# A change to a kernel

A Trainium2 kernel in raw Bass. Each change is traced through the code before it is run; then its result is given, and at the end why.

## The inputs

From the reference program:

~~~python
D_MODEL = 2048
BATCH = 1
SEQ = 256
DEPTH = 2
HEAD_DIM = 64
EPS = 1e-6
NEG = -1e30
A_WIDTH = D_MODEL // 2
A_BLOCKS = 16
A_BLOCK = A_WIDTH // A_BLOCKS
CONV_WIDTH = 4
RG_C = 8.0
B_HEADS = (D_MODEL // 2) // HEAD_DIM
B_WIDTH = B_HEADS * HEAD_DIM
DILATION_PAIRS = ((128, 1), (512, 4), (2048, 16))
EVEN_IN = 2 * A_WIDTH + 3 * B_WIDTH
EVEN_MIX = A_WIDTH + B_WIDTH
C_HEADS = D_MODEL // (2 * HEAD_DIM)
C_QK = HEAD_DIM
C_V = 2 * HEAD_DIM
ODD_IN = C_HEADS * (4 * C_QK + C_V)
ODD_MIX = C_HEADS * C_V
Q_BLOCK = 128
ROPE_THETA = 500000.0
ROT_DIM = HEAD_DIM // 4
D_FF = -(-8 * D_MODEL // (3 * 256)) * 256
N_EVEN = (DEPTH + 1) // 2
N_ODD = DEPTH // 2
kernel_name = "hybrid_rglru_dilated_diffattn_encoder"
~~~

The reference program's inputs, by name, type and shape:

~~~text
x: float32 [1, 256, 2048]
norm_mix_pre: float32 [2, 2048]
norm_mix_post: float32 [2, 2048]
norm_ffn_pre: float32 [2, 2048]
norm_ffn_post: float32 [2, 2048]
ev_w_in: float32 [1, 2048, 5120]
ev_conv_w: float32 [1, 4, 1024]
ev_conv_b: float32 [1, 1024]
ev_w_r: float32 [1, 2, 16, 64, 64]
ev_b_r: float32 [1, 2, 1024]
ev_w_i: float32 [1, 2, 16, 64, 64]
ev_b_i: float32 [1, 2, 1024]
ev_lam: float32 [1, 2, 1024]
ev_w_out: float32 [1, 2048, 2048]
od_w_in: float32 [1, 2048, 6144]
od_lam_q1: float32 [1, 64]
od_lam_k1: float32 [1, 64]
od_lam_q2: float32 [1, 64]
od_lam_k2: float32 [1, 64]
od_subln: float32 [1, 128]
od_w_out: float32 [1, 2048, 2048]
ffn_w_gate: float32 [2, 2048, 5632]
ffn_w_up: float32 [2, 2048, 5632]
ffn_w_down: float32 [2, 5632, 2048]
~~~

## The kernel

This version passes the check below. Parts that the changes do not touch are left out, as marked.

~~~python
import math
from contextlib import ExitStack
import numpy as np
import concourse.bass as bass
from concourse import mybir
F32 = mybir.dt.float32
F32R = mybir.dt.float32r
BF16 = mybir.dt.bfloat16
ALU = mybir.AluOpType
ACT = mybir.ActivationFunctionType
AX = mybir.AxisListType
P = 128
T = 256
NT = T // P
D = 2048
KC = 512
# ... lines 17 to 19 left out
NEG = -1e30
HD = 64
SCALE = HD ** -0.5
ROT = HD // 4
# ... lines 24 to 28 left out
CV = 2 * HD
# ... lines 30 to 40 left out
RG_X = 6
KEYS_SLOT = ((20, 31), (6, 12))
XP = T + CONV - 1
# ... lines 44 to 48 left out
    def __init__(self, kind, b=0, layer=None, slot=None, passes=(0, 3), src=None, what=None, g=0, t=0, c=0, i=0,
                 n=0, u=0, s=0, head=0, head_free=0, v_group=0, evac=None):
        self.kind, self.b, self.layer = kind, b, layer
# ... lines 52 to 61 left out
        self.u, self.n, self.first, self.last, self.layer = u, n, first, last, layer
# ... lines 63 to 67 left out
ENTRIES = ("P1B", "P1A", "d0", "P5A", "d1", "P5B", "P6A", "P6B", "P3B",
# ... lines 69 to 95 left out
        self.layer, self.j, self.index, self.first = layer, j, index, j == 0
# ... lines 97 to 103 left out
        h = 2 * len(DOWNS) * self.index + 2 * DOWNS.index(f"d{j}") + t
        return h % BANKS, h // BANKS
def drains(index, k):
    return (2 * len(DOWNS) * (index + 1) + BANKS - 1 - k) // BANKS
def loads_of(body):
    return FIRST_LOADS[len(EARLY):] if body.first else LOADS
class Part:
    def __init__(self, layer=0, tasks=None, bodies=None, tail=None):
        self.layer, self.tasks, self.bodies, self.tail = layer, tasks, bodies, tail
class Tail:
    def __init__(self, e, m):
        self.e, self.m = e, m
def ahead(u, lead):
    return u + 1 + min(lead, 1 + max(u, 0) // 2)
class Plan:
    def __init__(self):
        self.u = self.n = self.e = self.m = self.heads = self.ropes = 0
        self.stats = self.squares = self.updates = self.xm = 0
        self.y_gains, self.y_counts = {"pool": 0, "dve": 0}, {}
# ... lines 123 to 129 stand in the diff
        self.u += 1
        return Slot(self.u - 1, kg, n, first, last, w, **where)
def mixer_slots(plan, layer):
    slots, evacs, b = [], {}, 2 * layer
    def unit(w, kg, cb, region, first, last):
        slots.append(plan.slot(w, kg, plan.n, first, last, cb=cb, region=region, layer=layer))
        plan.n += last
    if layer == 0:
        order = ([("xr", g, 2 + g) for g in range(2)] + [("gate", g, g) for g in range(2)]
                 + [(w, g, 4 + 2 * i + g) for g in range(2) for i, w in enumerate("qkv")])
        groups, w_in, w_out = 2, "ev_in", "ev_out"
    else:
        columns = {"q": 0, "k": 4, "v": 8}
        order = [(w, g, columns[w] + g) for g in range(4) for w in ("qkv" if g else "qvk")]
        groups, w_in, w_out = 4, "od_in", "od_out"
    def put(slot, front=False, **what):
        task = Task(layer=layer, b=b, **what)
        slots[slot].post.insert(0, task) if front else slots[slot].post.append(task)
        return task
    for kg in range(NC):
# ... lines 150 to 152 left out
    for i, (what, g, cb) in enumerate(order):
# ... lines 154 to 156 left out
            for kg in range(NC):
                unit(w_in, kg, cb, "h", kg == 0, kg == NC - 1)
            s = len(slots) - 1
        head_free = plan.heads + HEADS_OF_GROUP * (g - 1) if g >= 2 else 0
        evacs[what, g] = put(s, kind="evac", what=what, g=g, n=slots[s].n, u=slots[s].u, s=s, head_free=head_free)
        if what in ("q", "k"):
            evacs[what, g].rope = plan.ropes
            plan.ropes += NT
    n_in = len(slots)
    for kg in range(NC):
        for cb in range(NC):
            unit(w_out, kg, cb, "y", True, True)
    for (what, g), evac in evacs.items():
        if what != "v":
            for t in range(NT):
                if (what, g) == ("xr", 0):
                    slots[evac.s + 1].mid.append(Task("T", b, layer, src=what, g=g, t=t, evac=evac))
                else:
                    put(evac.s + 1 + (what in ("q", "k")), kind="T", src=what, g=g, t=t, evac=evac)
    starts = [evacs["v", g].s + 1 + 2 * (layer == 0 and g == 0) for g in range(groups)]
# ... lines 177 to 183 stand in the diff
                    task = put(s, kind=kind, g=g, i=i, n=plan.heads + HEADS_OF_GROUP * g + i, v_group=evacs["v", g].n)
                    if kind == "pt" and layer == 1:
                        slots[s].early.append(Task("difference", n=task.n))
    for g, start in enumerate(starts):
        kg = g + 2 if layer == 0 else g
        last_head = plan.heads + HEADS_OF_GROUP * (g + 1) - 1
        if layer == 1:
            put(start + HEADS_OF_GROUP + 1, kind="heads", g=g)
            slots[start + HEADS_OF_GROUP + 2].early.append(Task("heads_scale", g=g))
        for t in range(NT):
            s = n_in if kg == 2 else start + HEADS_OF_GROUP + 2
            if layer == 1 and g < groups - 1:
                s += 1
            task = Task("T", b, layer, src="tok", g=kg, t=t, head=last_head)
            slots[s].post.insert(t if kg == 2 else len(slots[s].post), task)
    plan.heads += HEADS_OF_GROUP * groups
    if layer == 0:
        slot_of = [(12, 17, 21, 25)[i // 2] + 2 * (i % 2) for i in range(AT)]
        for i, s in enumerate(slot_of):
            put(RG_FIRST + i, kind="rg_conv", i=i)
# ... lines 204 to 218 left out
        put(s, kind="zero_keys", i=i)
# ... lines 220 to 256 left out
def boundary_tasks(b):
    return (lambda c, t: Task("update", b, c=c, t=t), lambda c, t: Task("T", b, src="x", g=c, t=t),
# ... lines 259 to 270 left out
        return next(i for i, task in enumerate(tasks) if task.kind == kind and task.u == u)
# ... lines 272 to 279 left out
def boundary(b, before, after):
    update, turn, square = boundary_tasks(b)
    add, y_square, rms_y, y_gain = y_tasks(b)
    s0, s1, s2, s3 = before
    a0, a1, a2, a3, a4, a5 = after
    u = s0.u
    tasks = half(s0, 0, [hi(u + 3)]) + half(s0, 1) + half(s1, 0, [lo(u + 2)], [hi(u + 4), add(s0, 1)])
    tasks += half(s1, 1, [], [lo(u + 3)]) + [add(s1, 0), y_square(s1, 0), hi(u + 5), add(s0, 0)] + half(s2, 0)
    tasks += [y_gain(1, 0, "dve"), lo(u + 4), add(s2, 0)] + half(s3, 0, [y_square(s0, 0)], [y_gain(0, 0, "dve")])
    tasks += [y_square(s2, 0), add(s3, 0), y_square(s3, 0), y_gain(2, 0), rms_y(0)] + half(s2, 1, [], [add(s1, 1)])
    tasks += [y_square(s0, 1), update(0, 0), add(s2, 1), hi(u + 6), lo(u + 5)]
# ... lines 291 to 303 left out
def last_boundary(b, before):
    update, turn, square = boundary_tasks(b)
    add, y_square, rms_y, y_gain = y_tasks(b)
    s0, s1, s2, s3 = before
    u = s0.u
    tasks = half(s0, 0) + [hi(u + 3), lo(u + 2)] + half(s1, 0) + [add(s0, 0), y_square(s0, 0), y_gain(0, 0)]
    tasks += half(s2, 0) + [add(s1, 0), y_square(s1, 0), y_gain(1, 0)] + half(s0, 1)
    tasks += [add(s2, 0), y_square(s2, 0), y_gain(2, 0), lo(u + 3), add(s0, 1), y_square(s0, 1), y_gain(0, 1)]
# ... lines 312 to 318 left out
def with_early_loads(tasks, body):
    ready = max(i for i, task in enumerate(tasks)
                if task.kind == "y_gain" and task.what == "pool" or task.kind == "T" and task.g == 1 and task.t == 1)
    early = [Task("early_load", src=body, what=name) for name in EARLY[:2]]
    return tasks[:ready + 1] + early + tasks[ready + 1:]
def number(plan, tasks):
    for task in tasks:
        if task.kind == "T":
            task.e = plan.e
            plan.e += 1
            if task.src != "x":
                plan.read["tok" if task.src == "tok" else "stage", task.t] = task.e
            key = {"x": ("x", task.b), "tok": ("y", task.layer)}.get(task.src, (task.src, task.layer))
            plan.ready[(*key, task.g, task.t)] = task.e
            plan.source[(*key, task.g, task.t)] = task
            if task.src == "tok":
                task.m = plan.m
                plan.m += 1
            if task.src == "x":
# ... lines 338 to 343 stand in the diff
            plan.pt[task.n] = task.e
        elif task.kind in ("rms_x", "rms_y"):
            task.stat, task.sq = plan.stats, plan.squares
            plan.stat[task.kind, task.b, task.t] = plan.stats
            plan.stats += 1
        elif task.kind in ("square", "y_square"):
            task.sq, task.update = plan.squares, plan.update.get((task.b, task.c, task.t))
            task.stat = plan.stat.get(("rms_x", task.b - 1, 0))
            plan.squares += 1
            if task.kind == "y_square":
                plan.squared[task.b, task.slot.cb, task.t] = plan.squares
        elif task.kind == "y_gain":
            task.sq, task.gained = plan.squared[task.b, task.c, task.t], plan.y_gains[task.what]
            plan.y_gained[task.b, task.c, task.t] = task.what, plan.y_gains[task.what]
            plan.y_gains[task.what] += 1
            plan.y_counts[task.b] = dict(plan.y_gains)
        if task.kind in ("evac", "silu"):
            task.stat = plan.stat["rms_x", task.b, 0]
        if task.kind == "update":
# ... lines 363 to 367 left out
        if task.kind in ("evac", "update", "pv", "s", "silu", "gate_up"):
            task.tok_free = [plan.read.get(("tok", t)) for t in range(NT)]
            task.stage_free = [plan.read.get(("stage", t)) for t in range(NT)]
        if task.kind == "s":
            task.prev_pt = plan.pt.get(task.n - 1)
# ... lines 373 to 385 left out
def make_plan():
    plan, before = Plan(), None
    for layer in range(2):
        slots = mixer_slots(plan, layer)
        plan.heads_of.append(plan.heads)
# ... lines 391 to 398 left out
        bodies = [Body(layer, j, plan.bodies + j, plan.u + len(ENTRIES) * j, 0, 0, n_gate)
                  for j in range(NF - 1)]
        for body, after in zip(bodies, bodies[1:]):
            body.next, after.prev = after, body
        plan.head_units.append([slot.u for slot in head])
        plan.last_ups.append(head[-1].u)
        plan.bodies += NF - 1
        plan.last_body.append(plan.bodies - 1)
# ... lines 407 to 410 left out
        tasks = (start + run(slots[n_start:-NC]) + with_early_loads(boundary(2 * layer + 1, slots[-NC:], head[:-2]), bodies[0]) + head_end(head[-2:], bodies[0]))
# ... lines 412 to 415 left out
        turns = [task for task in tasks if task.kind == "T" and task.src == "x" and task.b == b]
        plan.x_read.append((max(task.sq for task in tasks if task.kind == "square" and task.b == b) + 1,
                            max(task.e for task in turns) + 1))
        for task in turns:
            if task.g >= 2:
                plan.wholes[task.e] = len(plan.wholes) + 1
        plan.parts.append(Part(layer, tasks=tasks))
        for j in range(NF - 1):
            body = bodies[j]
# ... lines 425 to 427 left out
        plan.parts.append(Part(layer, bodies=bodies, tail=Tail(plan.e, plan.m)))
# ... lines 429 to 433 left out
        before = [plan.slot("down", 0, plan.n - NC + cb, True, True, cb=cb, region="y", layer=layer) for cb in range(NC)]
# ... lines 435 to 439 left out
    plan.parts.append(Part(tasks=tasks))
# ... lines 441 to 445 left out
def place_loads(plan):
# ... lines 447 to 450 left out
        plan.place[key] = Place(buf, count[buf], [wait[:2] for wait in free[buf]])
# ... lines 452 to 465 left out
    for part in plan.parts:
        for task in part.tasks or ():
# ... lines 468 to 471 left out
        for t in range(NT if part.bodies else 0):
            free[SPILLED + t] = ((("spill", t), part.layer, part.bodies[0].base - 1),)
        for body in part.bodies or ():
# ... lines 475 to 478 left out
        if part.bodies:
            for buf in (POST_GAIN, SPILLED, SPILLED + 1):
                plan.after[part.layer, buf] = [wait[:2] for wait in free[buf]]
def trunk(nc, x, norm_mix_pre, norm_mix_post, norm_ffn_pre, norm_ffn_post,
# ... lines 483 to 485 left out
    plan = make_plan()
# ... lines 487 to 490 left out
    with ExitStack() as ctx:
        def sb(name, shape, dt=F32):
            return ctx.enter_context(nc.sbuf_tensor(name, shape, dt))
        def sem(name):
            return ctx.enter_context(nc.semaphore(name))
# ... lines 496 to 500 left out
        h_hi = sb("h_hi", [P, D // P, T], F32R)
        h_lo = sb("h_lo", [P, D // P, T], F32R)
        y_hi = sb("y_hi", [P, 2 * KT, T], F32R)
        y_lo = sb("y_lo", [P, 2 * KT, T], F32R)
        tok = sb("tok", [P, NT, KC])
        stage = sb("stage", [P, NT, KC])
        with ExitStack() as attention:
            vb = [attention.enter_context(nc.sbuf_tensor(f"vb{i}", [P, NT, KC], F32)) for i in range(2)]
            kz = attention.enter_context(nc.sbuf_tensor("kz", [P, KT, 2, T], F32))
# ... lines 510 to 512 left out
        queries = sb("queries", [P, 2, KT, T])
        prob = sb("prob", [P, 2, T])
        probT = sb("probT", [P, 2, T])
        packed = probT[:, 0, 0:P]
        logc = sb("logc", [P, NT, T])
# ... lines 518 to 522 left out
        rot = sb("rot", [P, 2, KC // HD, ROT])
# ... lines 524 to 528 left out
        rgx = sb("rgx", [P, (RG_X - 2) * T])
# ... lines 530 to 534 left out
        left_hi = {"S1A": y_hi[:, KT:2 * KT, 0:P], "S2A": y_hi[:, KT:2 * KT, P:T], "S3B": h_hi[:, 0:KT, P:T], "S4B": h_hi[:, 2 * KT:3 * KT, P:T]}
        left_lo = {"S1A": y_lo[:, KT:2 * KT, 0:P], "S2A": y_lo[:, KT:2 * KT, P:T], "S3B": h_lo[:, 0:KT, P:T], "S4B": h_lo[:, 2 * KT:3 * KT, P:T]}
# ... lines 537 to 539 left out
        spare = [prob[:, :, :].rearrange("p a b -> p (a b)"), probT[:, :, :].rearrange("p a b -> p (a b)"), rgx[:, 0:KC], rgx[:, KC:2 * KC]]
# ... lines 541 to 545 left out
        rg_x = [gq[:, 1024 + T * i:1024 + T * (i + 1)] for i in range(2)]
        rg_x += [rgx[:, T * i:T * (i + 1)] for i in range(RG_X - 2)]
        rg_h = gq[:, 1536:2048].rearrange("p (d t) -> p d t", d=2)
        flat = yacc[:, :, :].rearrange("p t d -> p (t d)")
        halves = [flat[:, 2048 + 512 * i:2560 + 512 * i] for i in range(4)]
        for flat_buf in (qT[1][:, :, :].rearrange("p k t -> p (k t)"), kz_flat[:, KT * T:2 * KT * T]):
            halves += [flat_buf[:, 0:512], flat_buf[:, 512:1024]]
        halves = [part.rearrange("p (d t) -> p d t", d=2) for part in halves]
        rg_r, rg_i, rg_a, rg_t = [[halves[i], halves[4 + i]] for i in range(4)]
        xT = flat.rearrange("p (k t) -> p k t", k=D // P)
        geluT = flat[:, 0:AT * T].rearrange("p (i t) -> p i t", i=AT)
        ss_y, ss_x = small[:, 0:8].rearrange("p (t c) -> p t c", t=2), small[:, 8:16].rearrange("p (t c) -> p t c", t=2)
        var_y, var_x, rstd_y, rstd_x = small[:, 16:18], small[:, 18:20], small[:, 20:22], small[:, 22:24]
        mx, nmx = small[:, 24:26], small[:, 26:28]
        den = [small[:, 28 + 2 * i:30 + 2 * i] for i in range(2)]
        rden = small[:, 32:34]
        nlam, lam_e, lam_s = small[:, 34:35], small[:, 36:38], small[:, 38:40]
        sub_ss, sub_var, sub_r = small[:, 40:48], small[:, 48:56], small[:, 56:64]
        minus_half = small[:, 64:72]
# ... lines 565 to 572 stand in the diff
        xT_in = [None] + [sem(f"xT_in{c}") for c in range(1, NC)]
        x0_hi = sem("x0_hi")
        xT_hi = sem("xT_hi")
        xT_lo = sem("xT_lo")
        first_hi = sem("first_hi")
        first_lo = sem("first_lo")
        hi_done = sem("hi_done")
        lo_done = sem("lo_done")
        half_done = sem("half_done")
        unit_done = sem("unit_done")
        acc_free = [[sem(f"acc_free{i}{t}") for t in range(NT)] for i in range(2)]
        tp_done = sem("tp_done")
        tp_free = [sem(f"tp_free{i}") for i in range(2)]
        t_hi = sem("t_hi")
        x_in = [sem(f"x_in{c}") for c in range(NC)]
        ident_in = sem("ident_in")
        par_in = sem("par_in")
        gain_in = sem("gain_in")
        pre_in = sem("pre_in")
# ... lines 592 to 603 left out
        s_done = sem("s_done")
        max_part = sem("max_part")
        nmx_done = sem("nmx_done")
        s_free = sem("s_free")
        exp_done = sem("exp_done")
# ... lines 609 to 617 left out
        o_done = sem("o_done")
# ... lines 619 to 649 left out
        corner, upper = [bank[:, :, :].rearrange("p a b -> p (a b)") for bank in (sc, pv)]
# ... lines 651 to 657 left out
        block = ctx.enter_context(nc.Block())
# ... lines 659 to 678 left out
        def region_of(task):
            t = task.t
            if task.src == "x" or task.g >= 2:
                kt = KT * (task.g if task.src == "x" else task.g - 2)
                return [b[:, kt:kt + KT, t * P:(t + 1) * P] for b in (h_hi, h_lo)]
            return [b[:, KT * task.g:KT * (task.g + 1), t * P:(t + 1) * P] for b in (y_hi, y_lo)]
        def input_tile(e, k):
            bank = tp[e % 2] if k < KT // 2 else (sc, pv)[e % 2][:, :, :].rearrange("p a (b c) -> p (a b) c", b=2)
            return bank[:, k, :]
        @block.sync
        def _(sp):
# ... lines 690 to 718 left out
            def input_chunk(c):
                cols = slice(c * KC, (c + 1) * KC)
                sp.dma_start(xs[:, :, cols], x_rows[:, :, cols]).then_inc(x_in[c], 16)
            def input_T(c):
                tiles = slice(c * KT, (c + 1) * KT)
                sp.dma_start(xT[:, tiles, :], x_T.rearrange("(k p) t -> p k t", p=P)[:, tiles, :]).then_inc(xT_in[c], 16)
            def load_parameters():
# ... lines 726 to 731 left out
                for i, src in enumerate((od_lam_q1, od_lam_k1, od_lam_q2, od_lam_k2)):
                    sp.dma_start(lqk[:, HD * i:HD * (i + 1)], src[0].partition_broadcast(P)).then_inc(par_in, 16)
# ... lines 734 to 736 left out
            def recurrence_weights(i):
                for j, w in enumerate((ev_w_r, ev_w_i)):
                    for half in range(2):
                        p0 = HD * half
                        sp.dma_start(rg_w[i % 2][p0:p0 + HD, 2 * j:2 * j + 2, p0:p0 + HD],
# ... lines 742 to 752 left out
            def block_load(body, name):
                cols, rows = slice((body.j + 1) * KC, (body.j + 2) * KC), slice(body.j * KC, (body.j + 1) * KC)
                k = int(name[1])
                if name[0] == "d":
                    src = weights["down"][body.layer][rows, k * KC:(k + 1) * KC]
# ... lines 758 to 760 left out
            def load_slot(slot):
                block = NF - 1 if slot.w == "down" else slot.kg
                rows = slice(block * KC, (block + 1) * KC)
                src = weights[slot.w][slot.layer][rows, slot.cb * KC:(slot.cb + 1) * KC]
# ... lines 765 to 772 left out
            def task_of(task):
# ... lines 774 to 800 left out
                elif task.kind == "store":
                    cols = slice(task.c * KC, (task.c + task.n) * KC)
                    sp.wait_ge(upd_done, plan.update[4, task.c + task.n - 1, task.t] + 1)
                    sp.dma_start(out_rows[:, task.t, cols], xs[:, task.t, cols]).then_inc(stored, 16)
            for part in plan.parts:
# ... lines 806 to 809 left out
                for body in part.bodies:
# ... lines 811 to 814 left out
        def _(act):
            def tile_hi(kt):
                act.activation(h_hi[:, kt, :], xT[:, kt, :], ACT.Copy, scale=pre[:, 0, kt:kt + 1]).then_inc(xT_hi, 1)
# ... lines 818 to 827 left out
            def chunk_hi(c):
                act.wait_ge(xT_in[c], 16)
                for kt in range(c * KT, (c + 1) * KT):
                    tile_hi(kt)
# ... lines 832 to 860 left out
            def evac(task):
                slot, n = task.n % 2, task.n
                for t in range(NT):
# ... lines 864 to 866 left out
                    if task.what == "v":
                        if task.head_free:
                            act.wait_ge(o_done, task.head_free)
# ... lines 870 to 875 left out
                    act.activation(dst, acc[slot][t][:, :], func, scale=rstd_x[:, t:t + 1]).then_inc(acc_free[slot][t], 1)
            def input_hi(task):
                act.wait_ge(tp_done, task.e + 1)
                dst = region_of(task)[0]
                for k in range(KT):
                    kt = KT * task.g + k
                    act.activation(dst[:, k, :], input_tile(task.e, k), ACT.Copy,
                                   scale=pre[:, task.b, kt:kt + 1]).then_inc(x_hi, 1)
                    if k % 2 and task.e in plan.wholes:
                        for j in (k - 1, k):
                            kt = KT * task.g + j
                            ins = act.activation(yacc[:, task.t, kt * P:(kt + 1) * P], input_tile(task.e, j), ACT.Copy,
                                                 scale=pre[:, task.b, kt:kt + 1])
                        ins.then_inc(whole_done, 1)
            def transposed(task):
# ... lines 891 to 902 left out
                else:
                    if task.evac.head_free:
                        act.wait_ge(o_done, task.evac.head_free)
# ... lines 906 to 909 left out
                        return
                    dst = qT[task.g % 2][:, :, t0:t0 + P]
                act.activation(dst, tp[task.e % 2][:, :, :], ACT.Copy).then_inc(tp_free[task.e % 2], 1)
            def keys_transposed(task):
                t0, src = task.t * P, tp[task.e % 2]
                act.wait_ge(keys_zero, 2 * task.layer + min(task.g, 1) + 1)
                for m in range(2):
                    rows = slice(HD * m, HD * (m + 1))
                    ins = act.activation(keys[task.g % 2][rows, :, m, t0:t0 + P], src[rows, :, :], ACT.Copy)
                ins.then_inc(tp_free[task.e % 2], 1)
            def softmax(task):
                n = task.n
                act.wait_ge(nmx_done, n + 1)
                if n >= 2:
                    act.wait_ge(o_done, n - 1)
                if task.layer == 0:
                    for t in range(NT):
                        ins = act.activation(prob[:, t, :], prob[:, t, :], ACT.Exp, scale=SCALE, bias=nmx[:, t:t + 1],
                                             accum_out=den[n % 2][:, t:t + 1])
                    ins.then_inc(exp_done, 1)
# ... lines 930 to 936 stand in the diff
                n = task.n
                act.wait_ge(tp_done, task.e + 1)
                if n:
                    act.wait_ge(pv_done, n)
                flat_tp = tp[task.e % 2][:, :, :].rearrange("p a b -> p (a b)")
                flat_pt = probT[:, :, :].rearrange("p a b -> p (a b)")
                cols = 2 * T if task.layer == 0 else T
                act.activation(flat_pt[:, 0:cols], flat_tp[:, 0:cols], ACT.Copy).then_inc(tp_free[task.e % 2], 1)
            def values(task):
                if task.layer == 1:
                    hd, t = task.i // 2, task.i % 2
                    act.wait_ge(o_done, task.n + 1)
                    if task.n > 16:
                        act.wait_ge(sub_sq, task.n - 16)
                    if task.i == 0 and task.g:
                        act.wait_ge(sub_var_done, task.g)
                    act.activation(probT[:, 1, 0:CV], tok[:, t, hd * CV:(hd + 1) * CV], ACT.Square,
                                   accum_out=sub_ss[:, task.i:task.i + 1]).then_inc(sub_sq, 1)
            def parameters(i):
                if i == 0:
                    act.wait_ge(par_T, 1)
                    act.activation(par[:, :], sc[:, :, :].rearrange("p a b -> p (a b)")[:, 0:PAR], ACT.Copy).then_inc(par_sb, 1)
                elif i == 1:
                    act.wait_ge(prep_v, 1)
                    act.activation(poly[:, 0, :], poly[:, 1, :], ACT.Exp, scale=-1.0).then_inc(prep_a, 1)
                    act.wait_ge(prep_v, 4)
                    act.activation(lam_e, lam_s, ACT.Exp).then_inc(prep_a, 1)
            def gates(i):
# ... lines 965 to 970 left out
                for d in range(2):
                    col = AT * d + i
                    act.activation(r[:, d, :], sc[:, d, :], ACT.Tanh, scale=0.5, bias=par[:, C_BR + col:C_BR + col + 1]).then_inc(rg_act, 1)
                    act.activation(gate_i[:, d, :], pv[:, d, :], ACT.Tanh, scale=0.5, bias=par[:, C_BI + col:C_BI + col + 1]).then_inc(rg_act, 1)
                act.wait_ge(rg_act, RG_ACT * i + 4)
                for d in range(2):
                    col = AT * d + i
                    act.activation(a[:, d, :], r[:, d, :], ACT.Exp, scale=hc[:, 1, col:col + 1], bias=hc[:, 1, col:col + 1]).then_inc(rg_act, 1)
                    act.activation(tanh[:, d, :], r[:, d, :], ACT.Tanh, scale=hc[:, 0, col:col + 1], bias=hc[:, 0, col:col + 1]).then_inc(rg_act, 1)
# ... lines 980 to 986 left out
            def task_of(task):
                if task.kind == "T":
# ... lines 989 to 1008 left out
                elif task.kind == "pt":
                    prob_transposed(task)
                elif task.kind == "pv":
# ... lines 1012 to 1018 left out
            def silu(n, u, free):
                for t in range(NT):
                    wait_product(act, u, t)
                    free(t)
                    act.activation(stage[:, t, :], acc[n % 2][t][:, :], ACT.Silu, scale=rstd_x[:, t:t + 1]).then_inc(acc_free[n % 2][t], 1)
# ... lines 1024 to 1026 left out
            def left_high(name, layer):
# ... lines 1028 to 1030 left out
                act.activation(left_hi[name], spare_of[name].rearrange("p (k c) -> p k c", k=KT), ACT.Copy,
                               scale=-1.0 if name[:2] == "S2" else 1.0).then_inc(left_hi_done, 1)
# ... lines 1033 to 1051 left out
            def silu_part(body, t):
# ... lines 1053 to 1057 left out
                act.activation(stage[:, t, :], corner if t else gate_low, ACT.Silu, scale=rstd_x[:, t:t + 1]).then_inc(silu_done[t], 1)
# ... lines 1059 to 1166 left out
            for part in plan.parts:
# ... lines 1168 to 1171 left out
                first_block(part.bodies[0])
                for body in part.bodies[1:]:
                    block(body)
                unload(part.bodies[-1], 2, 0)
                unload(part.bodies[-1], 2, 1)
# ... lines 1177 to 1179 left out
        def _(pe):
            def warm_up():
                pe.wait_ge(zero_done, 2)
                for _ in range(WARM_UP):
                    pe.matmul(acc[1][1][:, 0:T], gq[:, 0:P], gq[:, 0:T], start=True, stop=True)
            def tile_unit(slot):
                u, n = slot.u, slot.n
                for k in range(KT):
                    for j, (a, w) in enumerate(((1, w_hi[u]), (1, w_lo[u]), (0, w_hi[u]))):
# ... lines 1189 to 1192 left out
                        kt = KT * slot.kg + k
                        if u % 2 == 0 and j == 0:
                            pe.wait_ge(*((xT_hi, kt) if kt else (x0_hi, 1)))
                        if u % 2 == 0 and j == 2:
                            pe.wait_ge(xT_lo, kt + 1)
                        for t in range(NT):
                            mm = pe.matmul(acc[n][t][:, :], operand(slot.lhs, a, k, t), w[:, k, :],
                                           start=slot.first and k == 0 and j == 0, stop=False)
                            if k == KT - 1 and j == 2:
                                mm.then_inc(unit_done if t else half_done, 1)
            def product(u, n, lhs, first, last, t, passes=(0, 3), high=None, low=None):
                hi_tile, lo_tile = w_hi[u % HI], w_lo[u % LO]
                for j in range(*passes):
# ... lines 1206 to 1216 left out
                    for k in range(KT):
                        mm = pe.matmul(acc[n % 2][t][:, :], operand(lhs, a, k, t), w[:, k, :],
                                       start=first and k == 0 and j == 0, stop=last and k == KT - 1 and j == 2)
                if passes[1] == 3:
                    mm.then_inc(unit_done if t else half_done, 1)
            def single(u, bank, a_hi, a_lo, start, stop, continues):
                hi_tile, lo_tile = w_hi[u % HI], w_lo[u % LO]
                pe.wait_ge(hi_done, u + 1)
                for j, (a, w) in enumerate(((a_hi, hi_tile), (a_hi, lo_tile), (a_lo, hi_tile))):
                    if j == 1:
                        pe.wait_ge(lo_done, u + 1)
                    for k in range(KT):
                        mm = pe.matmul(bank, a[:, k, :], w[:, k, :], start=start and k == 0 and j == 0, stop=stop and k == KT - 1 and j == 2,
                                       skip_group_check=continues)
                        if k == 0 and j == 0:
                            mm.then_inc(half_done, 1)
                mm.then_inc(unit_done, 1)
            def rows(kg, t):
                return [b[:, kg * KT:(kg + 1) * KT, t * P:(t + 1) * P] for b in (h_hi, h_lo)]
            def transposes(e, pieces):
                if e >= 2:
                    pe.wait_ge(tp_free[e % 2], e // 2)
                for dst, src in pieces:
                    ins = pe.transpose(dst, src, ident[:, :])
                ins.then_inc(tp_done, 1)
            def quarter(e, src, t):
                return [(tp[e % 2][:, k, :], src[:, t, k * P:(k + 1) * P]) for k in range(KT)]
            def task_of(task):
# ... lines 1245 to 1263 left out
                elif task.kind == "T":
# ... lines 1265 to 1269 left out
                    elif task.src == "tok":
                        if task.layer == 0:
                            pe.wait_ge(o_done, task.head + 1)
# ... lines 1273 to 1287 left out
                elif task.kind == "par" and task.i == 0:
                    pe.wait_ge(ident_in, 16)
                    pe.wait_ge(par_in, 16 * 12)
                    pe.transpose(sc[:, :, :].rearrange("p a b -> p (a b)")[:, 0:PAR], packed[0:PAR, :], ident[0:PAR, 0:PAR]).then_inc(par_T, 1)
                elif task.kind == "rg_gates":
                    i = task.i
                    pe.wait_ge(conv_done, i + 1)
                    pe.wait_ge(rgw_in[i % 2], 64 * (i // 2 + 1))
                    if i == 0:
                        pe.wait_ge(par_sb, 1)
                    else:
                        pe.wait_ge(rg_act, RG_ACT * (i - 1) + 4)
                    for j, bank in enumerate((sc, pv)):
                        for d in range(2):
                            mm = pe.matmul(bank[:, d, :], rg_w[i % 2][:, 2 * j + d, :], rg_x[i % RG_X], start=True, stop=True)
                    mm.then_inc(gates_done, 1)
                elif task.kind == "s0":
                    n = task.n
                    if n > 16:
                        pe.wait_ge(exp_done, n)
                    elif n:
# ... lines 1309 to 1314 stand in the diff
                                wait_event(pe, plan.ready[src, task.layer, task.g, t])
                    q, k, kt = qT[task.g % 2], keys[task.g % 2], task.i // 2
                    if task.layer == 0:
                        for t in range(NT):
                            mm = pe.matmul(sc[:, t, :], q[:, kt, t * P:(t + 1) * P], k[:, kt, task.i % 2, :],
# ... lines 1320 to 1327 stand in the diff
                        pe.wait_ge(exp_done, task.n + 1)
                        flat_tp = tp[task.e % 2][:, :, :].rearrange("p a b -> p (a b)")
                        transposes(task.e, [(flat_tp[:, j * T + t * P:j * T + (t + 1) * P], prob[:, t, j * P:(j + 1) * P])
                                            for j in range(2) for t in range(NT)])
                    else:
                        pe.wait_ge(att_done, task.n - 16 + 1)
                        transposes(task.e, [(tp[task.e % 2][:, j, :], prob[:, 0, j * P:(j + 1) * P]) for j in range(2)])
                elif task.kind == "pv":
                    n = task.n
# ... lines 1337 to 1342 stand in the diff
                    v = vb[task.g % 2]
                    if task.layer == 0:
                        for t in range(NT):
                            for j in range(2):
                                mm = pe.matmul(pv[:, 0, t * HD:(t + 1) * HD], probT[:, j, t * P:(t + 1) * P],
                                               v[:, j, task.i * HD:(task.i + 1) * HD], start=j == 0, stop=j == 1)
                    else:
                        flat_pt, hd = probT[:, 0, :], task.i // 2
                        for j in range(2):
                            mm = pe.matmul(pv[:, 0, 0:CV], flat_pt[:, j * P:(j + 1) * P], v[:, j, hd * CV:(hd + 1) * CV],
                                           start=j == 0, stop=j == 1)
                    mm.then_inc(pv_done, 1)
            warm_up()
            for part in plan.parts:
                if part.tasks:
                    for task in part.tasks:
                        task_of(task)
                    continue
                def down_operand(e, t, ready):
                    pe.wait_ge(*ready)
                    transposes(e + t, quarter(e + t, tok, t))
                def quarter_product(body, name):
# ... lines 1365 to 1367 left out
                    if name[:2] == "P1":
# ... lines 1369 to 1372 left out
                        bank, a, start = corner, rows(first, 0), opens
                    elif name[:2] == "P2":
                        if opens:
                            pe.wait_ge(copied["P1"], body.index + 1)
                        bank, a, start = gate_low, rows(second, 0), False
# ... lines 1378 to 1385 left out
                    elif name[:2] == "P4":
                        if opens:
                            pe.wait_ge(copied["P7"], body.index + 1)
                        bank, a, start = corner, rows(second, 1), False
# ... lines 1390 to 1402 left out
                def down(body, j):
                    u = body.u[f"d{j}"]
                    hi_tile, lo_tile = w_hi[u % HI], w_lo[u % LO]
                    for t in range(NT):
# ... lines 1407 to 1415 left out
                        for i, (a, w) in enumerate(((y_hi, hi_tile), (y_hi, lo_tile), (y_lo, hi_tile))):
# ... lines 1417 to 1420 left out
                            for kt in range(KT):
                                mm = pe.matmul(down_banks[k], a[:, kt, t * P:(t + 1) * P], w[:, kt, :],
                                               start=body.first and i == 0 and kt == 0, stop=i == 2 and kt == KT - 1,
                                               skip_group_check=not body.first)
                        mm.then_inc(unit_done if t else half_done, 1)
# ... lines 1426 to 1472 left out
                first_block(part.bodies[0])
                for body in part.bodies[1:]:
                    block(body)
                for t in range(NT):
                    down_operand(part.tail.e, t, (tok_ready[t], part.bodies[-1].index + 1))
        @block.vector
        def _(dve):
            def tile_lo(kt):
                dve.wait_ge(*((xT_hi, kt) if kt else (x0_hi, 1)))
                dve.scalar_tensor_tensor(h_lo[:, kt, :], xT[:, kt, :], pre[:, 0, kt:kt + 1], h_hi[:, kt, :].bitcast(F32),
# ... lines 1483 to 1494 left out
            def chunk_lo(c):
                for kt in range(c * KT, (c + 1) * KT):
                    tile_lo(kt)
# ... lines 1498 to 1516 left out
            def left_total(name, layer):
# ... lines 1518 to 1543 left out
                if name[:2] == "S1":
                    ins = dve.tensor_tensor(s1, s1, s3, ALU.subtract)
                elif name[:2] == "S3":
                    ins = dve.tensor_tensor(s3, s2, s3, ALU.subtract)
                elif name[:2] == "S2":
                    ins = dve.tensor_tensor(s2, s1, s2, ALU.add)
                else:
                    ins = dve.tensor_tensor(s4, s2, s4, ALU.subtract)
                ins.then_inc(left_sum, 1)
# ... lines 1553 to 1559 left out
            def input_lo(task):
                hi_ap, lo_ap = region_of(task)
                for k in range(KT):
                    kt = KT * task.g + k
# ... lines 1564 to 1566 left out
                    ins = dve.scalar_tensor_tensor(lo_ap[:, k, :], input_tile(task.e, k), pre[:, task.b, kt:kt + 1],
                                                   hi_ap[:, k, :].bitcast(F32), ALU.mult, ALU.subtract)
                ins.then_inc(tp_free[task.e % 2], 1)
            def mean(task):
# ... lines 1571 to 1577 left out
                dve.tensor_reduce(var, sums, AX.X, ALU.add).then_inc(var_part, 1)
                dve.wait_ge(var_part, task.stat + 1)
                dve.tensor_scalar(var, var, 1.0 / D, EPS, ALU.mult, ALU.add).then_inc(var_done, 1)
            def update(task):
# ... lines 1582 to 1587 left out
                cols = slice(task.c * KC, (task.c + 1) * KC)
# ... lines 1589 to 1591 left out
            def y_gain(task):
                dve.wait_ge(sq_done, task.sq)
                dve.wait_ge(gain_in, 16 * task.b)
                cols = slice(task.c * KC, (task.c + 1) * KC)
                y = yacc[:, task.t, cols]
                dve.tensor_tensor(y, y, post_gain[:, cols], ALU.mult).then_inc(yg_dve, 1)
            def add_output(n, u, cb, start, t):
                wait_product(dve, u, t)
                y, a = yacc[:, t, cb * KC:(cb + 1) * KC], acc[n % 2][t][:, :]
                if start:
                    dve.tensor_copy(y, a).then_inc(acc_free[n % 2][t], 1)
                else:
                    dve.tensor_tensor(y, a, y, ALU.add).then_inc(acc_free[n % 2][t], 1)
            def softmax(task):
                n = task.n
                dve.wait_ge(s_done, n + 1)
                if n:
                    dve.wait_ge(exp_done, n)
                if task.layer == 0:
                    if n:
                        dve.wait_ge(tp_done, task.prev_pt + 1)
                    for t in range(NT):
                        ins = dve.tensor_tensor_reduce(prob[:, t, :], sc[:, t, :], logc[:, t, :], 1.0, 3.0 * NEG,
                                                       ALU.add, ALU.max, mx[:, t:t + 1])
# ... lines 1616 to 1622 stand in the diff
                n, k = task.n, 3 * (task.n - 16)
                dve.wait_ge(exp_done, n + 1)
                if k:
                    dve.wait_ge(att_done, n - 16)
                dve.reciprocal(rden, den[n % 2]).then_inc(att_part, 1)
                dve.wait_ge(att_part, k + 1)
                dve.tensor_tensor(rden[:, 1:2], rden[:, 1:2], nlam, ALU.mult).then_inc(att_part, 1)
                dve.tensor_scalar(prob[:, 0, :], prob[:, 0, :], rden[:, 0:1], None, ALU.mult).then_inc(att_part, 1)
                dve.wait_ge(att_part, k + 3)
                dve.scalar_tensor_tensor(prob[:, 0, :], prob[:, 1, :], rden[:, 1:2], prob[:, 0, :], ALU.mult, ALU.add).then_inc(att_done, 1)
            def values(task):
                n = task.n
                dve.wait_ge(pv_done, n + 1)
                for t in range(NT):
                    if task.i == 0 and task.tok_free[t] is not None:
                        dve.wait_ge(tp_done, task.tok_free[t] + 1)
                if task.layer == 0:
                    if n:
                        dve.wait_ge(o_done, n)
                    dve.reciprocal(rden, den[n % 2]).then_inc(rden_done, 1)
                    dve.wait_ge(rden_done, n + 1)
                    for t in range(NT):
                        ins = dve.tensor_scalar(tok[:, t, task.i * HD:(task.i + 1) * HD], pv[:, 0, t * HD:(t + 1) * HD],
                                                rden[:, t:t + 1], None, ALU.mult)
                    ins.then_inc(o_done, 1)
                else:
                    hd, t = task.i // 2, task.i % 2
                    dve.tensor_copy(tok[:, t, hd * CV:(hd + 1) * CV], pv[:, 0, 0:CV]).then_inc(o_done, 1)
# ... lines 1651 to 1655 left out
            def heads_scale(g):
                dve.wait_ge(sub_rstd, g + 1)
                for i in range(HEADS_OF_GROUP):
                    o = tok[:, i % 2, i // 2 * CV:(i // 2 + 1) * CV]
                    ins = dve.scalar_tensor_tensor(o, o, sub_r[:, i:i + 1], sub_gain[:, :], ALU.mult, ALU.mult)
                ins.then_inc(heads_done, 1)
# ... lines 1662 to 1688 left out
            def task_of(task):
                if task.kind == "T":
# ... lines 1691 to 1728 left out
                elif task.kind == "heads":
                    heads_mean(task.g)
                elif task.kind == "pv":
# ... lines 1732 to 1741 left out
            def prep(ins):
                ins.then_inc(prep_v, 1)
                v[0] += 1
                dve.wait_ge(prep_v, v[0])
            def parameters(i):
                lam = par[:, C_LAM:C_LAM + 2 * AT]
                e, s, z, q = poly[:, 0, :], poly[:, 1, :], poly[:, 2, :], poly[:, 3, :]
                if i == 0:
# ... lines 1750 to 1752 left out
                    for j in range(2):
                        prep(dve.tensor_tensor_reduce(prob[:, j, 0:HD], lqk[:, 2 * HD * j:2 * HD * j + HD],
                                                      lqk[:, 2 * HD * j + HD:2 * HD * (j + 1)], 1.0, 0.0, ALU.mult, ALU.add,
# ... lines 1756 to 1873 left out
            for section in plan.parts:
# ... lines 1875 to 1878 left out
                first_block(section.bodies[0])
                for body in section.bodies[1:]:
                    block(body)
                gated(section.bodies[-1], 0)
                gated(section.bodies[-1], 1)
# ... lines 1884 to 1886 left out
        def _(pool):
# ... lines 1888 to 1897 left out
            def y_gain(task):
                pool.wait_ge(sq_done, task.sq)
                pool.wait_ge(gain_in, 16 * task.b)
                cols = slice(task.c * KC, (task.c + 1) * KC)
                y = yacc[:, task.t, cols]
                pool.tensor_tensor(y, y, post_gain[:, cols], ALU.mult).then_inc(yg_pool, 1)
            def rotate(task):
                for t in range(NT):
# ... lines 1906 to 1912 left out
                    heads = stage[:, t, :].rearrange("p (h e) -> p h e", e=HD)
                    h2 = ROT // 2
                    table = ropes[:, t, :].rearrange("p (o e) -> p o e", o=1)
                    def per_head(a, b):
                        return table[:, :, a:b].broadcast_to([P, KC // HD, b - a])
                    pool.tensor_tensor(rot[:, 0], heads[:, :, 0:ROT], per_head(0, ROT), ALU.mult).then_inc(rope_part, 1)
                    pool.tensor_tensor(rot[:, 1, :, 0:h2], heads[:, :, h2:ROT], per_head(ROT, ROT + h2), ALU.mult).then_inc(rope_part, 1)
                    pool.tensor_tensor(rot[:, 1, :, h2:ROT], heads[:, :, 0:h2], per_head(ROT + h2, 2 * ROT), ALU.mult).then_inc(rope_part, 1)
                    pool.wait_ge(rope_part, k + 3)
                    pool.tensor_tensor(heads[:, :, 0:ROT], rot[:, 0], rot[:, 1], ALU.add).then_inc(rope_done, 1)
            def convolve(i):
# ... lines 1924 to 1934 left out
                tmp, x_i = prob[:, 1, :], rg_x[i % RG_X]
                def tap(j, dst):
# ... lines 1937 to 1939 left out
                    pool.tensor_scalar(dst, xrT[:, i, j:j + T], *args).then_inc(conv_part, 1)
# ... lines 1941 to 1955 left out
            def task_of(task):
# ... lines 1957 to 1966 left out
                elif task.kind == "heads":
# ... lines 1968 to 1972 left out
            pool.memset(xrT[:, :, CONV // 2 + T:XP], 0.0).then_inc(zero_done, 1)
# ... lines 1974 to 1987 left out
            for section in plan.parts:
                for task in section.tasks or ():
                    task_of(task)
                for body in section.bodies or ():
# ... lines 1992 to 1995 left out
def log_counts():
    pairs = ((128, 1), (512, 4), (2048, 16))
    t, k = np.meshgrid(np.arange(T), np.arange(T), indexing="ij")
    count = sum(((t - k) % d == 0) & (abs(t - k) <= w // 2) for w, d in pairs)
    return np.where(count > 0, np.log(np.maximum(count, 1)) / SCALE, NEG).astype(np.float32)
def rope_tables():
    inv = np.float32(500000.0) ** (-np.arange(0, ROT, 2, dtype=np.float32) / np.float32(ROT))
    angle = (np.arange(T, dtype=np.float32)[:, None] * inv[None, :]).astype(np.float32)
# ... lines 2004 to 2008 left out
def kernel(**inputs):
# ... lines 2010 to 2018 left out
    arrays["x_T"] = np.ascontiguousarray(arrays["x"][0].T)
# ... lines 2020 to 2025 left out
~~~

## The check

Each version is built for the chip and then run in the instruction-level simulator with its race detector on. The run must end, and the outputs must be finite and agree with the reference within bounds. A version can fail by a data race, a semaphore race, a deadlock, NaN or inf, wrong values, a read of memory that it has not written, or a refusal by the build. The simulator fills memory that was never written with NaN and refuses most reads of bytes that still belong to an earlier tile. The race detector takes semaphore waits and drains, with what follows from them, as order. Queue order serves between TensorE's matmuls and transposes, except in the row-tile case below; on another engine it does not order a compute instruction's write after an earlier compute instruction's read, whatever the distance. It also counts as data races, when nothing orders them, two engines on one PSUM bank and 32-partition quadrant, reads included; two matmuls from different row tiles of one tiling mode into one bank and quadrant; and two Pool instructions in which different Q7 cores both read or both write the same 16 partitions, the cores being counted from each operand's start partition. A wait on an engine's compute instruction covers its earlier compute instructions. Most reads of SBUF or PSUM bytes last written under another tensor's name are refused, padding included.

## Change 1, to the kernel above

~~~diff
--- before.py
+++ after.py
@@ -123,7 +123,7 @@
         self.source = {}
         self.ready, self.read, self.pt, self.parts = {}, {}, {}, []
         self.stat, self.update, self.squared, self.y_gained = {}, {}, {}, {}
-        self.bodies = 0
+        self.bodies = self.scores = self.products = 0
         self.place, self.after, self.heads_of, self.head_units, self.x_read, self.wholes, self.last_body = {}, {}, [], [], [], {}, []
         self.last_ups = []
     def slot(self, w, kg, n, first, last, **where):
@@ -177,7 +177,7 @@
     if layer == 1:
         starts[0] = evacs["k", 0].s + 3
     for s in range(len(slots)):
-        for kind, lag in (("s0", 0), ("pt", 1), ("pv", 2), ("s", 0)):
+        for kind, lag in (("pv", 2), ("pt", 1), ("s0", 0), ("s", 0)):
             for g, start in enumerate(starts):
                 i = s - start - lag
                 if 0 <= i < HEADS_OF_GROUP:
@@ -338,6 +338,12 @@
                 task.m = plan.xm
                 task.update = plan.update.get((task.b, task.g, task.t))
                 plan.xm += KT
+        elif task.kind == "s0":
+            task.m = plan.products
+            plan.scores += 1
+        elif task.kind == "pv":
+            task.m = plan.scores
+            plan.products += 1
         elif task.kind == "pt":
             task.e = plan.e
             plan.e += 1
@@ -565,8 +571,9 @@
         nrstd = [small[:, 72 + 2 * i:74 + 2 * i] for i in range(2)]
         acc = [[ctx.enter_context(nc.psum_tensor(f"acc{i}{t}", [P, KC], F32)) for t in range(NT)] for i in range(2)]
         tp = [ctx.enter_context(nc.psum_tensor(f"tp{i}", [P, KT, P], F32)) for i in range(2)]
-        sc = ctx.enter_context(nc.psum_tensor("sc", [P, 2, T], F32))
-        pv = ctx.enter_context(nc.psum_tensor("pv", [P, 2, T], F32))
+        heads = ctx.enter_context(nc.psum_tensor("heads", [P, 4, T], F32))
+        sc, pv = heads[:, 0:2, :], heads[:, 2:4, :]
+        scores = heads[:, 0::3, :]
         landed = [sem(f"landed{i}") for i in range(BLOCK_RAW)]
         first_landed = [[sem(f"first_landed{u}{k}") for k in range(KT - 1)] for u in range(TILE_UNITS)]
         x0_in = [sem(f"x0_in{k}") for k in range(KT)]
@@ -930,7 +937,7 @@
                 else:
                     act.wait_ge(tp_done, task.prev_pt + 1)
                     for m in range(2):
-                        ins = act.activation(prob[:, m, :], sc[:, m, :], ACT.Exp, scale=SCALE, bias=nmx[:, m:m + 1],
+                        ins = act.activation(prob[:, m, :], scores[:, m, :], ACT.Exp, scale=SCALE, bias=nmx[:, m:m + 1],
                                              accum_out=den[n % 2][:, m:m + 1])
                     ins.then_inc(exp_done, 1)
             def prob_transposed(task):
@@ -1309,6 +1316,8 @@
                         pe.wait_ge(s_free, n)
                     else:
                         pe.wait_ge(rg_act, RG_ACT * (AT - 1) + 4)
+                    if task.m:
+                        pe.wait_ge(o_done, task.m)
                     if task.i == 0:
                         for src in "qk":
                             for t in range(NT):
@@ -1320,8 +1329,10 @@
                                            start=True, stop=True)
                     else:
                         t = task.i % 2
-                        mm = pe.matmul(sc[:, :, :].rearrange("p m t -> p (m t)"), q[:, kt, t * P:(t + 1) * P],
-                                       k[:, kt, :, :].rearrange("p m t -> p (m t)"), start=True, stop=True)
+                        for m in range(2):
+                            rows = slice(m * HD, (m + 1) * HD)
+                            mm = pe.matmul(scores[:, m, :], q[rows, kt, t * P:(t + 1) * P], k[rows, kt, m, :],
+                                           start=True, stop=True)
                     mm.then_inc(s_done, 1)
                 elif task.kind == "pt":
                     if task.layer == 0:
@@ -1337,6 +1348,10 @@
                     wait_event(pe, plan.pt[n])
                     if n:
                         pe.wait_ge(o_done, n)
+                    if task.layer == 1:
+                        pe.wait_ge(exp_done, task.m)
+                    else:
+                        pe.wait_ge(s_free, task.m)
                     if task.i == 0:
                         for t in range(NT):
                             wait_acc(pe, task.v_group, t)
@@ -1616,7 +1631,7 @@
                     ins.then_inc(s_free, 1)
                     dve.wait_ge(s_free, n + 1)
                 else:
-                    dve.tensor_reduce(mx, sc[:, :, :], AX.X, ALU.max).then_inc(max_part, 1)
+                    dve.tensor_reduce(mx, scores, AX.X, ALU.max).then_inc(max_part, 1)
                     dve.wait_ge(max_part, n - 16 + 1)
                 dve.tensor_scalar(nmx, mx, -SCALE, None, ALU.mult).then_inc(nmx_done, 1)
             def difference(task):
~~~

### Trace

1. The hunks, in order.
- `Plan`: counters `scores` and `products`, from 0.
- `mixer_slots`: per-slot order becomes pv, pt, s0, s; lags unchanged.
- `number`: `s0.m` = pv tasks numbered earlier, `pv.m` = s0 tasks numbered earlier.
- PSUM: `sc` and `pv` become views of one tensor `heads` [128, 4, 256] fp32; `scores = heads[:, 0::3, :]`.
- ScalarE softmax, layer 1: Exp reads `scores[:, m, :]`.
- TensorE s0: new wait `o_done >= task.m`.
- TensorE s0, layer 1: one K=128 matmul becomes two K=64 matmuls.
- TensorE pv: new wait on `exp_done` (layer 1) or `s_free` (layer 0) for `task.m`.
- VectorE softmax, layer 1: `tensor_reduce` reads `scores`.

2. Banks. Each row of `heads` is 1024 B. Rows 0-1 fill one 2 KiB bank (A, `sc`), rows 2-3 the next (B, `pv`). The total is four `acc`, two `tp` and two for `heads`, 8 banks as before, so with whole-bank neighbours `heads` starts on a bank edge. `0::3` picks rows 0 and 3: map 0 in the lower half of A, map 1 in the upper half of B. The pv product sits in row 2, the lower half of B. `corner`, `upper` and `input_tile` rearrange contiguous two-row views, addresses unchanged.

3. The two matmuls. m=0 reads partitions 0-63 of `q` and `k`, m=1 partitions 64-127: different row tiles, 128 output partitions, 256 columns each. Do they share a bank? m=0 writes A, m=1 writes B, so not with each other. `keys_transposed` writes `keys[rows, :, m, ...]`, exactly the rows read, and the dropped rows were the zeroed ones, so the sums are equal. `start=True` on B clears only bits, and each pv group starts its own two matmuls back to back. Consecutive s0 tasks are separated by `exp_done >= n`.

4. New conflict: bank B now has s0 (TensorE write), reduce (VectorE read), Exp (ScalarE read), pv (TensorE write), `values` (VectorE read). Single group, slot `start + i`: tasks pv(i-2), pt(i-1), s0(i), s(i). For n = 18 (i = 2): `s0.m` = 17, so it waits `o_done >= 17`, the copy of pv(16), which waited `pv_done >= 17`. B is free of pv(16) and its reader. For pv(17), next slot: `pv.m` = 19, so `exp_done >= 19`, Exp of head 18, which follows `nmx_done >= 19` and the reduce. `values(17)` waits `pv_done >= 18`, after those. s0(19) waits `o_done >= 18`, and reduce(19) and Exp(19) follow `s_done`. The chain on B is total: s0, reduce, Exp, pv, copy.

5. Do the counters match the semaphores? `o_done` rises once per pv task in task order, `s_free` once per layer-0 softmax, `exp_done` once per softmax. `pv.m` counts s0 tasks of earlier slots only, as pv now leads its slot, and each of those has its `s` in the same earlier slot. In layer 0 `pv.m` is at most 16, the final `s_free`, provided the parts are numbered in order; lines 391-398, 407-410 and 412-415 are left out. First layer-1 head, n = 16: `n > 16` is false, so `s_free >= 16`, plus `o_done >= 16`. Exp(15) in layer 0 reads `prob`, not PSUM, which leaves A free. Last head, n = 47: pv(46) and pv(47) both have m = 48, reached by s(47).

6. Can the new order within one group deadlock? TensorE in slot i: pv(i-2) needs pt(i-2)'s copy (ScalarE, slot i-1), `o_done >= n` (slot i-1) and Exp(i-1) (slot i-1). pt(i-1) needs `att_done`, from `difference`, placed in `slots[s].early` of the same slot, needing Exp(i-1). s0(i) needs `values(i-2)`, which VectorE reaches after `difference`. ScalarE: `values(i-2)` waits `o_done`, `prob_transposed(i-1)` waits `pv_done >= n` with n = i-1, meaning pv(i-2), now ahead of it. Softmax(i) waits `o_done >= n-1` and `tp_done` of `prev_pt`, still pt(i-1) since pt precedes s. Every wait points backwards in task order.

7. Do groups overlap in a slot? `HEADS_OF_GROUP` is left out; 16 heads in 2 groups and `sub_ss` of 8 give 8. NC = 2048/512 = 4 slots per projection, so `starts` are 12 apart in layer 1. For g = 0 the order is q, v, k, and `starts[0] = evacs["k",0].s + 3`; group 1's v ends 12 slots after that k, so `starts[1]` = k.s + 13, 10 later. Group 0 occupies start to start+9. No overlap. Layer 0: `starts[0]` = v.s + 3, `starts[1]` = v.s + 13, also 10 apart. Head numbers stay monotonic.

8. `probT` hazards under the new order. ScalarE `values(n)` writes `probT[:, 1, 0:CV]` in layer 1; pv reads `probT[:, 0, :]`, and the copy writes columns 0:256 only. Disjoint. The copy of pt(n) overwrites `probT` after `pv_done >= n`, unchanged. Successive Squares are ordered by `sub_sq`.

9. `prob` hazards. Layer 0 VectorE softmax(n) writes `prob` after `exp_done >= n` and `tp_done >= prev_pt+1`. Layer 1 Exp(n) waits the same `tp_done`, and pt(n-1) waited `att_done`, covering reads of both maps. `den[n%2]`: Exp(n) waits `o_done >= n-1`; layer 0 reads it in `values(n-2)`, layer 1 in `difference(n-2)`, earlier still. `mx` and `nmx` rewrites follow `exp_done >= n`. `rden` is used by `values` alone in layer 0 and `difference` alone in layer 1, with its own waits intact.

10. Layer 0 and `rg_gates`, which writes A and B. `slot_of` places recurrence tasks up to about slot 27, lines 204-218 left out. Layer 0 has xr, gate (16 slots, fewer if lines 154-156 differ), then q, k, v, so `starts[0]` is about 30. s0(0) waits `rg_act >= RG_ACT*(AT-1)+4`, the last gate reads of both banks, and every pv follows it. The reorder moves nothing before that wait.

11. One tensor name for both banks. Reads of `sc` and `pv` bytes now come under `heads`, and all writers use the same views. Row 3 is written by s0 before the reduce reads it. The strided reduce has input [128, 2, 256] with step 768 elements, spanning two banks; the Trainium skill, "Advanced Engine Details and Errata", allows one instruction to read several PSUM banks on trn2. The read skips rows 1-2, and row 2 is idle then by step 4. Row 1 is no longer written by the scores in layer 1; the later `corner` products are opened by matmuls whose calls are in left-out lines.

12. Mixed tiling modes: s0's 64-row tiles against pv's full tile on B are ordered by semaphores both ways (step 4). At the end of attention, later users of A and B follow tok transposes that depend on the last `o_done`.

13. Weighing. No certain fault was found. The riskiest new access is the m=1 score matmul into bank B beside the pv product, closed by `pe.wait_ge(o_done, task.m)` on one side and `pe.wait_ge(exp_done, task.m)` on the other. Remaining risk lies in a build refusal of the strided or merged PSUM views and in left-out scheduling lines. The version is expected to pass.

Verdict before the run: it passes the check (chance of passing: 80 in 100).

### Result

The version passed the check. It also gave the right result on a Trainium2 chip.

## Why change 1 passed

A near version failed with a data race:

~~~text
PsumBankConflict: PSUM bank conflict (core 0): PE WRITE(sc) and the earlier PE WRITE(sc) both use PSUM bank 6, partitions 0-31, and nothing orders them: the earlier instruction is PE instruction #5079 and engine PE is only synchronized with PE instructions through #5054. PSUM collision: two Tensor Engine matmuls from different row tiles (stationary operands at SBUF partitions 0 and 64, tiling mode 64x128) write the same PSUM bank quadrant (partitions 0-127 and 0-127) without ordering. The PE array runs different row tiles of one tiling mode concurrently; on trn2 this is NRT error 1004 (PSUM_COLLISION) at 4 or more fp32 columns per matmul and silently wrong sums at 1-2 columns.
[cut]
~~~

From that version to this one (the hunks that bear on the fault; 3 others are left out):

~~~diff
--- before.py
+++ after.py
@@ -178,5 +178,5 @@
         starts[0] = evacs["k", 0].s + 3
     for s in range(len(slots)):
-        for kind, lag in (("s0", 0), ("pt", 1), ("pv", 2), ("s", 0)):
+        for kind, lag in (("pv", 2), ("pt", 1), ("s0", 0), ("s", 0)):
             for g, start in enumerate(starts):
                 i = s - start - lag
@@ -339,4 +339,10 @@
                 task.update = plan.update.get((task.b, task.g, task.t))
                 plan.xm += KT
+        elif task.kind == "s0":
+            task.m = plan.products
+            plan.scores += 1
+        elif task.kind == "pv":
+            task.m = plan.scores
+            plan.products += 1
         elif task.kind == "pt":
             task.e = plan.e
@@ -566,6 +572,7 @@
         acc = [[ctx.enter_context(nc.psum_tensor(f"acc{i}{t}", [P, KC], F32)) for t in range(NT)] for i in range(2)]
         tp = [ctx.enter_context(nc.psum_tensor(f"tp{i}", [P, KT, P], F32)) for i in range(2)]
-        sc = ctx.enter_context(nc.psum_tensor("sc", [P, 2, T], F32))
-        pv = ctx.enter_context(nc.psum_tensor("pv", [P, 2, T], F32))
+        heads = ctx.enter_context(nc.psum_tensor("heads", [P, 4, T], F32))
+        sc, pv = heads[:, 0:2, :], heads[:, 2:4, :]
+        scores = heads[:, 0::3, :]
         landed = [sem(f"landed{i}") for i in range(BLOCK_RAW)]
         first_landed = [[sem(f"first_landed{u}{k}") for k in range(KT - 1)] for u in range(TILE_UNITS)]
@@ -1310,4 +1317,6 @@
                     else:
                         pe.wait_ge(rg_act, RG_ACT * (AT - 1) + 4)
+                    if task.m:
+                        pe.wait_ge(o_done, task.m)
                     if task.i == 0:
                         for src in "qk":
@@ -1323,5 +1332,5 @@
                         for m in range(2):
                             rows = slice(m * HD, (m + 1) * HD)
-                            mm = pe.matmul(sc[:, m, :], q[rows, kt, t * P:(t + 1) * P], k[rows, kt, m, :],
+                            mm = pe.matmul(scores[:, m, :], q[rows, kt, t * P:(t + 1) * P], k[rows, kt, m, :],
                                            start=True, stop=True)
                     mm.then_inc(s_done, 1)
@@ -1340,4 +1349,8 @@
                     if n:
                         pe.wait_ge(o_done, n)
+                    if task.layer == 1:
+                        pe.wait_ge(exp_done, task.m)
+                    else:
+                        pe.wait_ge(s_free, task.m)
                     if task.i == 0:
                         for t in range(NT):
~~~

Layer 1 scores now come from two K=64 matmuls whose operands `q[rows, ...]` and `k[rows, kt, m, :]` start at partitions 0 and 64. They are different row tiles, which queue order does not separate. The Trainium skill, "PSUM — Partial Sum Buffer", says such tiles may not use one bank at the same time.

`scores = heads[:, 0::3, :]` keeps them apart. Each row is 256 fp32, 1024 B, so row 0 lies in the first 2 KiB bank and row 3 in the second.

The near version wrote `sc[:, m, :]`, rows 0 and 1 of one bank. Its message names two PE writes to `sc` in bank 6, stationary operands at partitions 0 and 64, mode 64x128: the m=0 and m=1 matmuls of one head, the only printed matmuls into `sc` with 64-partition operands at 0 and 64, with no wait between them. The original kernel used a single full-height matmul there.

The move puts map 1 in the bank of `pv`. `pe.wait_ge(o_done, task.m)` holds the score matmuls until the VectorE copy of earlier products has finished, and `pe.wait_ge(exp_done, task.m)` holds a product until Exp has read the scores of every s0 issued before it, which within a group includes the next head's. Putting pv ahead of s0 in the slot keeps `pv.m` from counting an s0 whose softmax comes later in that slot, so both waits point backwards; the old order with these waits is not run.

The trace in hindsight. The forecast was right. Step 3 decided it: m=0 and m=1 land in different banks; step 4 closed the bank shared with `pv`. Steps 5, 7, 10, 11 and 12 rested on left-out lines: the numbering order, `HEADS_OF_GROUP`, the recurrence slots with the estimate "about 30", the openers of `corner`, and the later users of both banks. Step 2 inferred bank alignment of `heads`. The pass settles the doubts of step 13: the build accepts the merged tensor and the strided two-bank `tensor_reduce`, and the schedule ends without deadlock. The chip run gave the right result.

To carry over. When one matmul is split into row tiles starting at different partitions, work out in bytes which PSUM bank each output lands in, since two row tiles of one tiling mode that write the same partition quadrant need separate banks, or a semaphore wait or a drain between them. If an output moves into a bank already in use, check the waits against that bank's writers and readers in both directions.
